# A change to a kernel

A Trainium2 kernel in Tile. Each change is traced through the code before it is run; then its result is given, and at the end why.

## The inputs

From the reference program:

~~~python
D_MODEL = 1024
BATCH = 1
SEQ = 256
DEPTH = 2
HEAD_DIM = 64
N_HEADS_MOBA = 6
N_HEADS_MLA = 4
N_HEADS_FOX = 6
MOBA_BLOCK = 256
MOBA_TOPK = 3
MOBA_Q_BLOCK = 32
Q_BLOCK = 128
MLA_Q_RANK = 256
MLA_KV_RANK = 128
MLA_NOPE_DIM = 64
MLA_ROPE_DIM = 32
MLA_V_DIM = 64
MLA_QK_DIM = MLA_NOPE_DIM + MLA_ROPE_DIM
ROPE_THETA = 10000.0
T5_BUCKETS = 32
T5_MAX_DIST = 1024
D_FF = 2816
CONV_WIDTH = 3
NORM_EPS = 1e-6
NEG_INF = -1e30
W_MOBA = N_HEADS_MOBA * HEAD_DIM
W_MLA = N_HEADS_MLA * MLA_V_DIM
W_FOX = N_HEADS_FOX * HEAD_DIM
MIX_WIDTH = W_MOBA + W_MLA + W_FOX
PROJ_SIZES = (W_MOBA, W_MOBA, W_MOBA, MLA_Q_RANK, MLA_KV_RANK, MLA_ROPE_DIM, W_FOX, W_FOX, W_FOX, N_HEADS_FOX)
PROJ_COLS = sum(PROJ_SIZES)
kernel_name = "hymba_moba_mla_fox_convffn"
_drawn_inputs = setup_inputs
def setup_inputs(seed: int = 0) -> dict:
    key = jax.random.key(seed)
    ks = jax.random.split(key, 20)
    f32 = jnp.float32
    def nrm(k, shape, fan_in):
        return jax.random.normal(k, shape, f32) * (fan_in ** -0.5)
    def gain(k, shape):
        return 1.0 + 0.1 * jax.random.normal(k, shape, f32)
    L = DEPTH
    return {
        "x": jax.random.normal(ks[0], (BATCH, SEQ, D_MODEL), f32),
        "rel_bias": 0.5 * jax.random.normal(ks[1], (T5_BUCKETS, N_HEADS_MOBA), f32),
        "ln_mix_pre": gain(ks[2], (L, D_MODEL)),
        "ln_mix_post": gain(ks[3], (L, D_MODEL)),
        "ln_ffn_pre": gain(ks[4], (L, D_MODEL)),
        "ln_ffn_post": gain(ks[5], (L, D_MODEL)),
        "w_in": nrm(ks[6], (L, D_MODEL, PROJ_COLS), D_MODEL),
        "b_f": 2.0 + 0.5 * jax.random.normal(ks[7], (L, N_HEADS_FOX), f32),
        "q_norm": gain(ks[8], (L, MLA_Q_RANK)),
        "kv_norm": gain(ks[9], (L, MLA_KV_RANK)),
        "w_uq": nrm(ks[10], (L, MLA_Q_RANK, N_HEADS_MLA * MLA_QK_DIM), MLA_Q_RANK),
        "w_ukv": nrm(ks[11], (L, MLA_KV_RANK, N_HEADS_MLA * (MLA_NOPE_DIM + MLA_V_DIM)), MLA_KV_RANK),
        "w_o": nrm(ks[12], (L, MIX_WIDTH, D_MODEL), MIX_WIDTH),
        "w_up": nrm(ks[13], (L, D_MODEL, 2 * D_FF), D_MODEL),
        "conv_w": nrm(ks[14], (L, CONV_WIDTH, 2 * D_FF), CONV_WIDTH),
        "conv_b": 0.01 * jax.random.normal(ks[15], (L, 2 * D_FF), f32),
        "w_down": nrm(ks[16], (L, D_FF, D_MODEL), D_FF),
    }
def setup_inputs(seed=0):
    import zlib
    import numpy as np
    out = dict(_drawn_inputs(seed))
    spreads = {}
    factors = {'conv_b': 4.448}
    for name, (base, spread) in spreads.items():
        noise = np.random.default_rng([zlib.crc32(name.encode()), seed]).standard_normal(out[name].shape)
        drawn = base * np.exp(spread * noise) if base else spread * noise
        out[name] = __import__('jax').numpy.asarray(drawn.astype(out[name].dtype))
    for name, factor in factors.items():
        out[name] = (out[name] * factor).astype(out[name].dtype)
    return out
~~~

## The kernel

This version passes the check below.

~~~python
import math
from contextlib import ExitStack
import numpy as np
import concourse.bass as bass
import concourse.tile as tile
from concourse import mybir
from concourse._compat import with_exitstack
F32 = mybir.dt.float32
F32R = mybir.dt.float32r
AF = mybir.ActivationFunctionType
ALU = mybir.AluOpType
AX = mybir.AxisListType
D = 1024
S = 256
L = 2
HA, HB, HC = 6, 4, 6
PCOLS = 2726
FF = 2816
NJ = FF // 128
EXP_SET, GELU_SET = "natural_log_exp_and_others", "gelu_apprx_tanh_and_others"
NI = NJ // 2
AHEAD = 6
WBUFS = 8
RBUFS = 5
SKEW = 4
EPS = 1e-6
NEG = -1e30
QK = 96
C_U, C_M, C_R = 0, 128, 384
C_W = C_R + 2 * 96
def _consts():
    d = np.zeros((128, 256 + C_W), np.float32)
    c = d[:, 256:]
    p = np.arange(128)
    d[p, p] = 1.0
    c[:, C_U:C_U + 128] = (p[:, None] <= p[None, :])
    d[p, 128 + 127 - p] = 1.0
    j = np.arange(256)
    c[:, C_M:C_M + 256] = np.where(j[None, :] <= p[:, None] + 128, 0.0, NEG)
    inv = (np.float32(10000.0) ** (-np.arange(16, dtype=np.float32) / np.float32(16))).astype(np.float32)
    ang = np.arange(S, dtype=np.float32)[:, None] * inv[None, :]
    cos, sin = np.cos(ang).astype(np.float32), np.sin(ang).astype(np.float32)
    s = np.float32(QK ** -0.5)
    for t in range(2):
        r = slice(t * 128, (t + 1) * 128)
        tab = np.concatenate([cos[r], cos[r], sin[r], cos[r] * s, cos[r] * s, sin[r] * s], axis=1)
        c[:, C_R + t * 96:C_R + (t + 1) * 96] = tab
    n = np.arange(S)
    large = 16 + (np.log(np.maximum(n, 1).astype(np.float32) / np.float32(16))
                  / np.float32(math.log(64)) * np.float32(16)).astype(np.int32)
    bucket = np.where(n < 16, n, np.minimum(large, 31))
    oh = np.zeros((32, 256), np.float32)
    oh[bucket[255 - n], n] = 1.0
    return d, oh
@with_exitstack
def kernel_body(ctx: ExitStack, tc: tile.TileContext, x, rel_bias, ln_mix_pre, ln_mix_post,
                             ln_ffn_pre, ln_ffn_post, w_in, b_f, q_norm, kv_norm, w_uq, w_ukv, w_o,
                             w_up, conv_w, conv_b, w_down, cst_d, oh_d, out):
    nc = tc.nc
    pool = lambda n, b, **k: ctx.enter_context(tc.tile_pool(name=n, bufs=b, **k))
    const = pool("const", 1)
    raw = pool("raw", RBUFS)
    wpool = pool("wpool", WBUFS)
    xtp = pool("xtp", 2)
    q4 = pool("q4", 7)
    lay = pool("lay", 1)
    work = pool("work", 2)
    small = pool("small", 4)
    wk_p = pool("wkp", 8, space=bass.MemoryType.PSUM)
    drm = pool("drm", 1, space=bass.MemoryType.DRAM)
    def wk():
        return wk_p.tile([128, 512], F32, name="wk")
    def acc():
        return [wk(), wk()]
    def t2(shape, dt=F32):
        return work.tile(shape, dt, name="t2", bufs=4)
    def bcast(ap, n):
        return bass.AP(tensor=ap.tensor, offset=ap.offset, ap=[[0, 128], [1, n]])
    def feat_pair():
        xx = xtp.tile([128, 8, 2, S], F32R, name="xx")
        return xx[:, :, 0, :], xx[:, :, 1, :]
    def both(ah, k):
        a = ah[:, k, :]
        p = [list(v) for v in a.ap]
        p[-1][1] = 2 * S
        return bass.AP(tensor=a.tensor, offset=a.offset, ap=p)
    def tok(t):
        return slice(t * 128, t * 128 + 128)
    xt = [const.tile([128, D], F32, name=f"x{t}") for t in range(2)]
    x_v = x.rearrange("b (t p) d -> (b t) p d", p=128)
    cst = const.tile([128, C_W], F32, name="cst")
    ident = const.tile([128, 128], F32, name="ident")
    def gain(ap):
        g = lay.tile([128, D], F32, name="gain", bufs=2)
        nc.sync.dma_start(g, bcast(ap, D))
        return g
    ctx.enter_context(tc.manual_schedule())
    g0 = work.tile([128, D], F32, name="g0", tag="scr", bufs=2)
    nc.gpsimd.memset(g0, 0.0)
    oh = work.tile([32, 256 + HA], F32, name="oh", tag="pr", bufs=4)
    for c in (slice(0, 512), slice(512, 1024)):
        nc.sync.dma_start(xt[0][:, c], x_v[0][:, c])
    nc.scalar.dma_start(ident, cst_d[:, 0:128])
    nc.scalar.dma_start(g0[0:1, :], ln_mix_pre[0:1])
    ones = work.tile([128, 128], F32, name="ones", tag="pr", bufs=4)
    nc.vector.memset(ones, 0.0)
    nc.vector.memset(ones[0:1, :], 1.0)
    warm = t2([128, 512])
    nc.vector.memset(warm, 0.0)
    mhalf = const.tile([128, 1], F32, name="mhalf")
    nc.vector.memset(mhalf, -0.5)
    epsb = const.tile([128, 1], F32, name="epsb")
    nc.vector.memset(epsb, EPS)
    umat = cst[:, C_U:C_U + 128]
    onec = const.tile([128, 1], F32, name="onec")
    nc.vector.memset(onec, 1.0)
    onem = onec.to_broadcast([128, 128])
    mask = cst[:, C_M:C_M + 256]
    wps = wk()
    nc.tensor.matmul(wps, ones, warm, start=True, stop=True)
    gps0 = acc()
    for i in range(2):
        nc.tensor.matmul(gps0[i], ones, g0[:, 512 * i:512 * i + 512], start=True, stop=True)
    def plan():
        for l in range(L):
            wi = w_in[l].rearrange("(k p) c -> p k c", p=128)
            def nat_slabs(nm, c0, n):
                for h in range(4):
                    yield (l, nm, h), (wi[:, 2 * h:2 * h + 2, c0:c0 + n], (2, n))
            def qk_slabs(nm, c0):
                for i in range(6):
                    k = 4 * (i % 2)
                    yield (l, nm, i), (wi[:, k:k + 4, c0 + 256 * (i // 2):c0 + 256 * (i // 2) + 256], (4, 256))
            yield from nat_slabs("c", 1152, 416)
            yield from nat_slabs("v", 768, 384)
            qa_ = list(qk_slabs("qa", 0))
            yield from qa_[:2]
            yield (l, "uq", 0), (w_uq[l].rearrange("(k p) c -> p k c", p=128), (2, 384))
            yield (l, "uk", 0), (w_ukv[l], (512,))
            yield from qa_[2:]
            yield from nat_slabs("f", 2336, 390)
            yield from qk_slabs("qc", 1568)
            wo = w_o[l].rearrange("(k p) c -> k p c", p=128)
            for i in range(8):
                yield (l, "o", i), (wo[i], (1024,))
            wu = w_up[l].rearrange("(k p) c -> p k c", p=128)
            wd = w_down[l].rearrange("(k p) c -> k p c", p=128)
            for i in range(NI + 1):
                if i < 2:
                    for h in range(4):
                        yield (l, "gu", 4 * i + h), ([wu[:, 2 * h:2 * h + 2, c0 + 256 * i:c0 + 256 * i + 256]
                                                      for c0 in (0, FF)], (2, 2, 256))
                elif i < NI:
                    for nm, c0 in (("g", 0), ("u", FF)):
                        for h in range(2):
                            yield (l, nm, 2 * i + h), (wu[:, 4 * h:4 * h + 4, c0 + 256 * i:c0 + 256 * i + 256],
                                                       (4, 256))
                if i:
                    for a in range(2):
                        yield (l, "d", 2 * i - 2 + a), (wd[2 * i - 2 + a], (1024,))
    slabs = list(plan())
    index = {k: i for i, (k, _) in enumerate(slabs)}
    loaded = {}
    nxt = [0]
    staged = []
    nxd = [0]
    done = [0]
    left = [{"d": 4}.get(k[1], 2) for k, _ in slabs]
    hold = [False]
    def shaped(t, shp):
        v = t[:, :int(np.prod(shp))]
        if len(shp) == 3:
            return v.rearrange("p (a g b) -> p a g b", g=shp[1], b=shp[2])
        return v if len(shp) == 1 else v.rearrange("p (a b) -> p a b", b=shp[-1])
    def fetch(upto=10 ** 6, eng=None):
        while nxd[0] < min(nxt[0] + RBUFS, len(slabs), upto):
            _, (src, shp) = slabs[nxd[0]]
            nxd[0] += 1
            st = raw.tile([128, 1024], F32, name="st")
            if len(shp) == 3:
                for g in range(2):
                    nc.sync.dma_start(shaped(st, shp)[:, :, g, :], src[g])
            else:
                (eng or nc.sync).dma_start(shaped(st, shp), src)
            staged.append(st)
    lows = []
    def hi_next():
        key, (_, shp) = slabs[nxt[0]]
        nxt[0] += 1
        n = int(np.prod(shp))
        st = staged.pop(0)
        h = wpool.tile([128, 1024], F32R, name="wh")
        lo = wpool.tile([128, 1024], F32R, name="wl")
        nc.scalar.activation(h[:, :n], st[:, :n], AF.Copy)
        lows.append((h, lo, st, n))
        loaded[key] = (shaped(h, shp), shaped(lo, shp))
    def lo_next():
        if lows:
            h, lo, st, n = lows.pop(0)
            nc.vector.tensor_tensor(lo[:, :n], st[:, :n], h[:, :n].bitcast(F32), op=ALU.subtract)
    def split_next():
        hi_next()
        lo_next()
    def split_last():
        hi_next()
        lo_next()
    def convert(upto):
        fetch()
        while lows:
            lo_next()
        while nxt[0] <= min(upto, len(slabs) - 1) and nxt[0] - done[0] < WBUFS:
            split_next()
            fetch()
    def slab(key):
        i = index[key]
        convert(i if hold[0] else i + AHEAD)
        assert key in loaded, key
        left[i] -= 1
        done[0] += left[i] == 0
        return loaded[key]
    def mm3(o, stat, mov, start, stop):
        nc.tensor.matmul(o, stat[0], mov[0], start=start, stop=False)
        nc.tensor.matmul(o, stat[0], mov[1], start=False, stop=False)
        nc.tensor.matmul(o, stat[1], mov[0], start=False, stop=stop)
    def mm3s(o, pairs, start, stop):
        n = len(pairs)
        for i, (stat, mov) in enumerate(pairs):
            nc.tensor.matmul(o, stat[0], mov[0], start=start and i == 0, stop=False)
            nc.tensor.matmul(o, stat[0], mov[1], start=False, stop=False)
        for i, (stat, mov) in enumerate(pairs):
            nc.tensor.matmul(o, stat[1], mov[0], start=False, stop=stop and i == n - 1)
    def split(src, dh, dl):
        nc.scalar.activation(dh, src, AF.Copy)
        nc.vector.tensor_tensor(dl, src, dh.bitcast(F32), op=ALU.subtract)
    def rstd(ms):
        r = small.tile([128, 1], F32, name="r")
        nc.gpsimd.tensor_tensor(r, ms, epsb, op=ALU.add)
        nc.gpsimd.tensor_tensor(r, r, mhalf, op=ALU.pow)
        return r
    HALF = (slice(0, 512), slice(512, 1024))
    def rstd2(src, then=None):
        junk = work.tile([128, 512], mybir.dt.bfloat16, name="junk", bufs=1)
        ms = small.tile([128, 2], F32, name="ms")
        r = small.tile([128, 2], F32, name="r")
        for i in range(2):
            nc.scalar.activation(junk, src[i], AF.Square, scale=1.0 / 32, accum_out=ms[:, i:i + 1])
            if i == 0 and then is not None:
                then()
        def fin():
            nc.gpsimd.tensor_tensor(r[:, 0:1], ms[:, 0:1], epsb, op=ALU.add)
            nc.gpsimd.tensor_tensor(r[:, 1:2], r[:, 0:1], ms[:, 1:2], op=ALU.add)
            nc.gpsimd.tensor_tensor(r[:, 0:1], r[:, 1:2], mhalf, op=ALU.pow)
            return r[:, 0:1]
        return fin
    def scr():
        return work.tile([128, D], F32, name="scr", bufs=2)
    def prenorm(t, g, then=None, mid=None):
        fin = rstd2([xt[t][:, c] for c in HALF], then)
        if mid is not None:
            mid()
        r = fin()
        hn = scr()
        for i in range(2):
            nc.vector.scalar_tensor_tensor(hn[:, HALF[i]], xt[t][:, HALF[i]], r, g[i], op0=ALU.mult, op1=ALU.mult)
        return hn
    def to_feat(t, hn, xh, xl):
        for q in range(2):
            ps = wk().rearrange("p (c f) -> p c f", c=4)
            for c in range(4):
                nc.tensor.transpose(ps[:, c, :], hn[:, (4 * q + c) * 128:(4 * q + c + 1) * 128], ident)
            s = (slice(None), slice(4 * q, 4 * q + 4), tok(t))
            split(ps, xh[s], xl[s])
    def postnorm(t, a, g, dst=None, mid=None):
        fin = rstd2(a)
        y = scr()
        for i in (0, 1):
            nc.vector.tensor_tensor(y[:, HALF[i]], a[i], g[:, HALF[i]], op=ALU.mult)
        if mid is not None:
            mid()
        r = fin()
        for c in HALF:
            nc.vector.scalar_tensor_tensor(xt[t][:, c], y[:, c], r, xt[t][:, c], op0=ALU.mult, op1=ALU.add)
            if dst is not None:
                nc.sync.dma_start(dst[:, c], xt[t][:, c])
    def halves(g):
        return [g[:, c] for c in HALF]
    wbias = const.tile([128, HA, S], F32, name="wbias")
    hk = []
    def bias_loads():
        nc.gpsimd.dma_start(oh[:, :256], oh_d)
        nc.gpsimd.dma_start(oh[:, 256:], rel_bias)
    def bias_start():
        ps = wk()
        nc.tensor.matmul(ps[:HA, :256], oh[:, 256:], oh[:, :256], start=True, stop=True)
        rr = work.tile([HA, 384], F32, name="rr", tag="pr", bufs=4)
        nc.vector.memset(rr[:, 256:], NEG)
        nc.vector.tensor_copy(rr[:, :256], ps[:HA, :256])
        sd = drm.tile([HA, 384], F32, name="sd")
        nc.gpsimd.dma_start(sd, rr)
        jm = work.tile([128, 128], F32, name="jm", tag="pr", bufs=4)
        nc.gpsimd.dma_start(jm, cst_d[:, 128:256])
        hk.append(xtp.tile([128, HA, S], F32, name="hk", tag="xx"))
        nc.gpsimd.dma_start(hk[0], bass.AP(tensor=sd.tensor, offset=sd.offset, ap=[[1, 128], [384, HA], [1, S]]))
        hk.append(jm)
    def bias_end():
        for i in range(3):
            ps = wk()
            nc.tensor.matmul(ps, hk[1], hk[0][:, 2 * i:2 * i + 2, :].rearrange("p a b -> p (a b)"),
                             start=True, stop=True)
            nc.scalar.activation(wbias[:, 2 * i:2 * i + 2, :].rearrange("p a b -> p (a b)"), ps, AF.Copy)
    act_set = nc.scalar.preload_act_table_set
    out_v = out.rearrange("b (t p) d -> (b t) p d", p=128)
    identr = const.tile([6, 6], F32R, name="identr")
    hn_next = [None, None]
    for l in range(L):
        lc = lay.tile([128, 390], F32, name="lc")
        if l == 0:
            xh, xl = feat_pair()
        else:
            xh, xl = nx
        vs = [q4.tile([128, 1024], F32, name="q4") for _ in range(2)]
        qs = [q4.tile([128, 4, S], F32, name="q4") for _ in range(2)]
        def vtile(kind, t, h):
            if kind == "a":
                return vs[0][:, t * 384 + h * 64:t * 384 + h * 64 + 64]
            if kind == "c":
                return vs[1][:, t * 384 + h * 64:t * 384 + h * 64 + 64]
            return vs[t][:, 768 + h * 64:768 + h * 64 + 64]
        def feat(i):
            return qs[i // 4][:, i % 4, :]
        def nat_piece(ps, nm, t, n, h):
            wh, wl = slab((l, nm, h))
            mm3s(ps[:, :n], [((xh[:, 2 * h + k, tok(t)], xl[:, 2 * h + k, tok(t)]), (wh[:, k, :], wl[:, k, :]))
                             for k in range(2)], h == 0, h == 3)
        def nat(nm, t, n):
            ps = wk()
            for h in range(4):
                nat_piece(ps, nm, t, n, h)
            return ps
        cT_ = lay.tile([128, 2, 3, S], F32R, name="cT", tag="b6")
        cT = [cT_[:, 0], cT_[:, 1]]
        kr = lay.tile([128, 2, 32], F32, name="kr")
        sp = lay.tile([128, 2, 6], F32, name="sp")
        def rope(dst, src, tab, nh):
            cs = tab[:, None, 0:32].to_broadcast([128, nh, 32])
            sn = tab[:, None, 32:48].to_broadcast([128, nh, 16])
            a = work.tile([128, 2, HB, 32], F32, name="rp", tag="junk", bufs=1)[:, :, :nh, :]
            nc.vector.tensor_tensor(a[:, 1, :, 0:16], src[:, :, 16:32], sn, op=ALU.mult)
            nc.vector.tensor_tensor(a[:, 1, :, 16:32], src[:, :, 0:16], sn, op=ALU.mult)
            nc.vector.tensor_tensor(a[:, 0], src, cs, op=ALU.mult)
            nc.vector.tensor_tensor(dst[:, :, 0:16], a[:, 0, :, 0:16], a[:, 1, :, 0:16], op=ALU.subtract)
            nc.vector.tensor_tensor(dst[:, :, 16:32], a[:, 0, :, 16:32], a[:, 1, :, 16:32], op=ALU.add)
        def c_norm(t, ps):
            sq = t2([128, 384])
            cn = t2([128, 384])
            for o, n in ((0, 256), (256, 128)):
                ms = small.tile([128, 1], F32, name="ms")
                nc.scalar.activation(sq[:, o:o + n], ps[:, o:o + n], AF.Square, scale=n ** -0.5, accum_out=ms)
                r = rstd(ms)
                nc.vector.scalar_tensor_tensor(cn[:, o:o + n], ps[:, o:o + n], r, lc[:, o:o + n],
                                               op0=ALU.mult, op1=ALU.mult)
            rope(kr[:, t:t + 1, :], ps[:, None, 384:416], cst[:, C_R + 96 * t:C_R + 96 * t + 48], 1)
            return cn
        def c_feat(t, cn):
            pt = wk()
            for c in range(3):
                nc.tensor.transpose(pt[:, c * 128:c * 128 + 128], cn[:, c * 128:c * 128 + 128], ident)
            split(pt[:, :384].rearrange("p (c f) -> p c f", c=3), cT[0][:, :, tok(t)], cT[1][:, :, tok(t)])
        def f_end(t, ps):
            z = small.tile([128, 6], F32, name="z")
            nc.vector.tensor_tensor(z, ps[:, 384:390], lc[:, 384:390], op=ALU.add)
            nc.scalar.activation(vs[1][:, t * 384:t * 384 + 384], ps[:, :384], AF.Copy)
            az = small.tile([128, 6], F32, name="az")
            nc.vector.scalar_tensor_tensor(az, z, -1.0, z, op0=ALU.mult, op1=ALU.max)
            e = small.tile([128, 6], F32, name="e")
            nc.scalar.activation(e, az, AF.Exp, scale=-1.0)
            u = small.tile([128, 6], F32, name="u")
            nc.vector.tensor_scalar(u, e, 1.0, None, op0=ALU.add)
            lg = small.tile([128, 6], F32, name="lg")
            nc.scalar.activation(lg, u, AF.Ln)
            nc.vector.scalar_tensor_tensor(e, u, -1.0, e, op0=ALU.add, op1=ALU.subtract)
            nc.vector.tensor_tensor(lg, lg, e, op=ALU.subtract)
            nc.vector.tensor_scalar(z, z, -1.0, 0.0, op0=ALU.mult, op1=ALU.max)
            nc.vector.tensor_tensor(sp[:, t, :], z, lg, op=ALU.add)
        def proj(o, nm, i, a, k0, ah, al):
            wh, wl = slab((l, nm, 2 * i + k0 // 4))
            c = slice(a * 128, a * 128 + 128)
            mm3s(o, [((wh[:, k % 4, c], wl[:, k % 4, c]), (ah[:, k, :], al[:, k, :])) for k in range(k0, k0 + 4)],
                 k0 == 0, k0 == 4)
        def qk_end(i, ps, base):
            for a in range(2):
                f = 2 * i + a
                nc.scalar.activation(feat(base + f), ps[:, a, :], AF.Copy, scale=0.125 if f < 3 else 1.0)
        def qk_group(nm, i, base):
            ps = wk().rearrange("p (a b) -> p a b", a=2)
            for a in range(2):
                for k0 in (0, 4):
                    proj(ps[:, a, :], nm, i, a, k0, xh, xl)
            qk_end(i, ps, base)
        qbk = []
        qk_nat = {}
        def mla_up(t):
            uqh, uql = slab((l, "uq", 0))
            ukh, ukl = slab((l, "uk", 0))
            s_ = float(np.float32(QK ** -0.5))
            ps = wk()
            for k in range(2):
                mm3(ps[:, :384], (cT[0][:, k, tok(t)], cT[1][:, k, tok(t)]), (uqh[:, k, :], uql[:, k, :]),
                    k == 0, k == 1)
            pq = ps[:, :384].rearrange("p (h e) -> p h e", e=QK)
            qn = t2([128, HB, QK])
            nc.scalar.activation(qn[:, :, :64], pq[:, :, :64], AF.Copy, scale=s_)
            rope(qn[:, :, 64:], pq[:, :, 64:], cst[:, C_R + 96 * t + 48:C_R + 96 * t + 96], HB)
            pk_ = wk()
            mm3(pk_, (cT[0][:, 2, tok(t)], cT[1][:, 2, tok(t)]), (ukh, ukl), True, True)
            pk = pk_.rearrange("p (h e) -> p h e", e=128)
            kn = t2([128, HB, QK])
            nc.scalar.activation(kn[:, :, :64], pk[:, :, :64], AF.Copy)
            nc.vector.tensor_copy(kn[:, :, 64:], kr[:, t:t + 1, :].to_broadcast([128, HB, 32]))
            nc.scalar.activation(vs[t][:, 768:].rearrange("p (h e) -> p h e", e=64), pk[:, :, 64:], AF.Copy)
            qk_nat[t] = (qn, kn)
        def mla_feat(t):
            for src, dst in zip(qk_nat[t], qbk):
                pt = wk()
                for h in range(HB):
                    nc.tensor.transpose(pt[:QK, h * 128:h * 128 + 128], src[:, h, :], ident)
                nc.scalar.activation(dst[:QK, :, tok(t)], pt[:QK].rearrange("p (h q) -> p h q", h=HB), AF.Copy)
        nb = []
        fx = {}
        def fox_sum():
            gps = wk()
            nc.tensor.matmul(gps[:6, 16:144], sp[:, 0, :], umat, start=True, stop=True)
            nc.tensor.matmul(gps[:6, 144:272], sp[:, 0, :], onem, start=True, stop=False)
            nc.tensor.matmul(gps[:6, 144:272], sp[:, 1, :], umat, start=False, stop=True)
            nc.tensor.matmul(gps[:, 0:6], umat, sp[:, 0, :], start=True, stop=True)
            nc.tensor.matmul(gps[:, 6:12], onem, sp[:, 0, :], start=True, stop=False)
            nc.tensor.matmul(gps[:, 6:12], umat, sp[:, 1, :], start=False, stop=True)
            gr = t2([6, 2, S], F32R)
            split(gps[:6, 16:272], gr[:, 0, :], gr[:, 1, :])
            g = lay.tile([128, 12], F32, name="g")
            nc.vector.tensor_copy(g, gps[:, :12])
            fx["g"], fx["gr"] = g, gr
            nb.extend(lay.tile([128, HC, 128 * (t + 1)], F32, name=f"nb{t}", tag=("b3", "b6")[t]) for t in range(2))
        def fox_bias(i):
            g, gr = fx["g"], fx["gr"]
            ps = wk().rearrange("p (a b) -> p a b", a=2)
            for a in range(2):
                sel = identr[:, 2 * i + a:2 * i + a + 1].to_broadcast([6, 128])
                nc.tensor.matmul(ps[:, a, :], sel, gr[:, 0, :], start=True, stop=False)
                nc.tensor.matmul(ps[:, a, :], sel, gr[:, 1, :], start=False, stop=True)
            for a in range(2):
                h = 2 * i + a
                for t in range(2):
                    n = 128 * (t + 1)
                    nc.vector.scalar_tensor_tensor(nb[t][:, h, :], ps[:, a, :n], g[:, 6 * t + h:6 * t + h + 1],
                                                   mask[:, 256 - n:], op0=ALU.subtract, op1=ALU.add)
        def pair_qk(hds):
            scs = [wk() for _ in hds]
            for t in range(2):
                for (q, k, _, _, _), sc in zip(hds, scs):
                    if t == 0:
                        nc.tensor.matmul(sc[:, :128], q[:, :128], k[:, :128], start=True, stop=True)
                    else:
                        nc.tensor.matmul(sc[:, 128:384], q[:, 128:], k, start=True, stop=True)
            return scs
        RG = (slice(0, 128), slice(128, 384))
        def softmax_exp(hds, scs):
            res = []
            for hd, sc in zip(hds, scs):
                nm = small.tile([128, 2], F32, name="nm")
                sm = small.tile([128, 2], F32, name="sm")
                pr = work.tile([128, 384], F32, name="pr", bufs=4)
                for t in range(2):
                    nc.vector.tensor_tensor_reduce(out=pr[:, RG[t]], in0=sc[:, RG[t]], in1=hd[2][t], scale=-1.0,
                                                   scalar=3.0e38, op0=ALU.add, op1=ALU.min,
                                                   accum_out=nm[:, t:t + 1])
                    nc.scalar.activation(pr[:, RG[t]], pr[:, RG[t]], AF.Exp, scale=-1.0,
                                         bias=nm[:, t:t + 1], accum_out=sm[:, t:t + 1])
                res.append((pr, sm))
            return res
        def softmax_div(res):
            for pr, sm in res:
                ri = small.tile([128, 2], F32, name="ri")
                nc.vector.reciprocal(ri, sm)
                for t in range(2):
                    nc.vector.tensor_scalar(pr[:, RG[t]], pr[:, RG[t]], ri[:, t:t + 1], None, op0=ALU.mult)
            return [pr for pr, _ in res]
        def pair_t(prs):
            out = []
            for pr in prs:
                pT = wk()
                for kb in range(3):
                    nc.tensor.transpose(pT[:, kb * 128:kb * 128 + 128], pr[:, kb * 128:kb * 128 + 128], ident)
                pS = work.tile([128, 384], F32, name="pS", bufs=2)
                nc.scalar.activation(pS, pT[:, :384], AF.Copy)
                out.append(pS)
            return out
        def pair_pv(hds, pSs, o):
            for (_, _, _, v, r), pS in zip(hds, pSs):
                nc.tensor.matmul(o[r, :], v[0], pS[:, :256], start=True, stop=False)
            for (_, _, _, v, r), pS in zip(hds, pSs):
                nc.tensor.matmul(o[r, 128:], v[1], pS[:, 256:], start=False, stop=True)
        def heads():
            for h in range(HA):
                r = slice(64 * (h % 2), 64 * (h % 2) + 64)
                yield (lambda h=h, r=r: (feat(h // 2)[r], feat(3 + h // 2)[r], [wbias[:, h, 128:], wbias[:, h, :]],
                                         [vtile("a", t, h) for t in range(2)], r))
            for h in range(HB):
                r = slice(64 * (h % 2), 64 * (h % 2) + 64)
                yield (lambda h=h, r=r: (qbk[0][:QK, h, :], qbk[1][:QK, h, :], [mask[:, 128:], mask],
                                         [vtile("b", t, h) for t in range(2)], r))
            for h in range(HC):
                r = slice(64 * (h % 2), 64 * (h % 2) + 64)
                yield (lambda h=h, r=r: (feat(6 + h // 2)[r], feat(9 + h // 2)[r], [nb[0][:, h, :], nb[1][:, h, :]],
                                         [vtile("c", t, h) for t in range(2)], r))
        def small_loads():
            nc.sync.dma_start(lc[:, :256], bcast(q_norm[l], 256))
            nc.sync.dma_start(lc[:, 256:384], bcast(kv_norm[l], 128))
            nc.sync.dma_start(lc[:, 384:390], bcast(b_f[l], 6))
        if l == 0:
            act_set(EXP_SET)
            fetch(1)
            hn = [prenorm(0, gps0, lambda: [nc.scalar.dma_start(xt[1][:, c], x_v[1][:, c]) for c in HALF]), None]
            fetch(2, nc.scalar)
            split_next()
            fetch(4, nc.scalar)
            to_feat(0, hn[0], xh, xl)
        else:
            hn = hn_next
        cps = [wk(), wk()]
        vps = [wk(), wk()]
        def c_piece(t, h):
            nat_piece(cps[t], "c", t, 416, h)
        def v_piece(t, h):
            nat_piece(vps[t], "v", t, 384, h)
        def v_end(t):
            nc.scalar.activation(vs[0][:, 384 * t:384 * t + 384], vps[t][:, :384], AF.Copy)
        if l == 0:
            hold[0] = True
            c_piece(0, 0)
            split_next()
            c_piece(0, 1)
            hn[1] = prenorm(1, gps0)
            split_next()
            bias_loads()
            to_feat(1, hn[1], xh, xl)
            small_loads()
            nc.sync.dma_start(cst[:, C_R:], cst_d[:, 256 + C_R:])
            hold[0] = False
            for t, h in ((1, 0), (1, 1), (0, 2), (1, 2), (0, 3), (1, 3)):
                c_piece(t, h)
            nc.vector.tensor_copy(identr, ident[:6, :6])
            cn = [c_norm(t, cps[t]) for t in range(2)]
            bias_start()
            for h in range(4):
                for t in range(2):
                    v_piece(t, h)
            nc.sync.dma_start(cst[:, :C_R], cst_d[:, 256:256 + C_R])
            v_end(0)
            v_end(1)
            c_feat(0, cn[0])
            c_feat(1, cn[1])
        else:
            small_loads()
            hold[0] = False
            c_piece(0, 0)
            c_piece(0, 1)
            c_piece(0, 2)
            c_piece(0, 3)
            cn0 = c_norm(0, cps[0])
            for h in range(3):
                v_piece(0, h)
            to_feat(1, hn[1], xh, xl)
            v_piece(0, 3)
            v_end(0)
            for h in range(4):
                c_piece(1, h)
            cn1 = c_norm(1, cps[1])
            c_feat(0, cn0)
            for h in range(4):
                v_piece(1, h)
            v_end(1)
            c_feat(1, cn1)
        qk_group("qa", 0, 0)
        mla_up(0)
        mla_up(1)
        qk_group("qa", 1, 0)
        g_post = gain(ln_mix_post[l])
        qbk.extend(q4.tile([128, 4, S], F32, name="q4") for _ in range(2))
        qs.append(q4.tile([128, 4, S], F32, name="q4"))
        mla_feat(0)
        if l == 0:
            bias_end()
        mh, ml = feat_pair()
        fill = []
        def f_fill(t):
            st = {}
            def piece(h):
                if h == 0:
                    st["ps"] = wk()
                nat_piece(st["ps"], "f", t, 390, h)
                if h == 3:
                    f_end(t, st["ps"])
            return [(1.0, lambda h=h: piece(h)) for h in range(4)]
        def q_fill(nm, i, base):
            st = {}
            def piece(a, k0):
                if a == 0 and k0 == 0:
                    st["ps"] = wk().rearrange("p (a b) -> p a b", a=2)
                proj(st["ps"][:, a, :], nm, i, a, k0, xh, xl)
                if a == 1 and k0 == 4:
                    qk_end(i, st["ps"], base)
            return [(1.44, lambda a=a, k0=k0: piece(a, k0)) for a in range(2) for k0 in (0, 4)]
        fill += q_fill("qa", 2, 0) + [(1.05, lambda: mla_feat(1))] + f_fill(0) + f_fill(1) + q_fill("qc", 0, 6) + [(1.0, fox_sum)]
        q2 = q_fill("qc", 1, 6)
        for i in range(3):
            fill += [q2[i]] + [q2[3]] * (i == 2) + [(0.5, lambda i=i: fox_bias(i))]
        wacc = {}
        def wo_piece(t, k):
            if t not in wacc:
                wacc[t] = acc()
            a = wacc[t]
            wh, wl = slab((l, "o", k))
            for n in range(2):
                c = slice(n * 512, n * 512 + 512)
                mm3(a[n], (mh[:, k, tok(t)], ml[:, k, tok(t)]), (wh[:, c], wl[:, c]), k == 0, k == 7)
        def pump(us):
            while fill and us > fill[0][0] / 2:
                c, f = fill.pop(0)
                f()
                us -= c
            return us
        hl = list(heads())
        hd, pr, pS = {}, {}, {}
        def step(n, per, ahead=0.5):
            m = n - 1
            hd[n] = [hl[2 * n](), hl[2 * n + 1]()]
            sc = pair_qk(hd[n])
            if m >= 0:
                pS[m] = pair_t(pr[m])
            e = softmax_exp(hd[n], sc)
            had = pump(min(1.45, per))
            pr[n] = softmax_div(e)
            had = pump(per * ahead - 1.45 + had)
            if m >= 0:
                values(m)
            pump(per * (1 - ahead) + had)
        def values(m):
            o = wk()[:, :256]
            pair_pv(hd[m], pS[m], o)
            split(o, mh[:, m, :], ml[:, m, :])
        step(0, 6.9)
        total = sum(c for c, _ in fill)
        for n in range(1, 5):
            step(n, total / 4)
        pump(1e9)
        g_fpre = gain(ln_ffn_pre[l])
        fill += q_fill("qc", 2, 6)
        step(5, 6.0, 1.0)
        pump(1e9)
        for n, wo in ((6, ((0, 0), (0, 1), (0, 2))), (7, ((0, 3), (0, 4)))):
            fill += [(1.4, lambda t=t, k=k: wo_piece(t, k)) for t, k in wo]
            step(n, 1.4 * len(wo))
            pump(1e9)
        act_set(GELU_SET)
        wo_piece(1, 0)
        pS[7] = pair_t(pr[7])
        wo_piece(0, 5)
        wo_piece(0, 6)
        values(7)
        wo_piece(1, 1)
        wo_piece(0, 7)
        hold[0] = True
        for k in (2, 3):
            wo_piece(1, k)
        lo_next()
        postnorm(0, wacc[0], g_post, mid=hi_next)
        lo_next()
        hn0 = prenorm(0, halves(g_fpre), mid=hi_next)
        for k in (4, 5, 6):
            wo_piece(1, k)
        fh, fl = feat_pair()
        to_feat(0, hn0, fh, fl)
        wo_piece(1, 7)
        lo_next()
        fetch()
        hi_next()
        postnorm(1, wacc[1], g_post, mid=split_last)
        lo_next()
        fetch()
        hn1 = prenorm(1, halves(g_fpre), mid=hi_next)
        lo_next()
        split_next()
        hold[0] = False
        ct = t2([88, 2, 128])
        cw = conv_w[l].rearrange("k (j p) -> (k j) p", p=128)
        nc.sync.dma_start(ct[:, 0, :], cw[0:88])
        nc.sync.dma_start(ct[:44, 1, :], cw[88:132])
        nc.sync.dma_start(ct[44:88, 1, :], conv_b[l].rearrange("(j p) -> j p", p=128))
        cv = lay.tile([128, 176], F32, name="cv")
        def conv_prep():
            ps = wk()
            nc.tensor.transpose(ps[:, 0:88], ct[:, 0, :], ident[:88, :88])
            nc.tensor.transpose(ps[:, 88:176], ct[:, 1, :], ident[:88, :88])
            nc.vector.tensor_copy(cv, ps[:, :176])
        def up_nat(i, t, mid=None):
            ps = wk()
            for h in range(4):
                if mid is not None and h == 3:
                    mid()
                wh, wl = [w.rearrange("p k g c -> p k (g c)") for w in slab((l, "gu", 4 * i + h))]
                mm3s(ps, [((fh[:, 2 * h + k, tok(t)], fl[:, 2 * h + k, tok(t)]), (wh[:, k, :], wl[:, k, :]))
                          for k in range(2)], h == 0, h == 3)
            nc.scalar.activation(un[t][:, i, :], ps, AF.Copy)
        def up_feat(i, us):
            for a in range(2):
                for t in range(2):
                    for g in range(2):
                        nc.tensor.transpose(us[a][:, g, tok(t)], un[t][:, i, 256 * g + 128 * a:256 * g + 128 * a + 128],
                                            ident)
            conv_glu(i, us)
        def up(i, us, parts, mid=None):
            for n, (g, a) in enumerate(parts):
                if mid is not None and n == 2:
                    mid()
                ps = wk()
                c = slice(a * 128, a * 128 + 128)
                for k0 in (0, 4):
                    wh, wl = slab((l, "gu"[g], 2 * i + k0 // 4))
                    for k in range(k0, k0 + 4):
                        nc.tensor.matmul(ps, wh[:, k % 4, c], both(fh, k), start=k == 0, stop=False)
                    for k in range(k0, k0 + 4):
                        nc.tensor.matmul(ps[:, :S], wl[:, k % 4, c], fh[:, k, :], start=False, stop=k == 7)
                if a not in us:
                    us[a] = t2([128, 2, S])
                nc.scalar.activation(us[a][:, g, :], ps[:, S:], AF.Copy)
                nc.vector.tensor_tensor(us[a][:, g, :], ps[:, :S], us[a][:, g, :], op=ALU.add)
        def conv_glu(i, us, parts=(0, 1)):
            if i not in hs:
                hp = q4.tile([128, 2, 2, S], F32R, name="hp", tag="q4")
                hs[i] = [(hp[:, a, 0, :], hp[:, a, 1, :]) for a in range(2)]
            ys, ges = {}, {}
            for a in parts:
                j = 2 * i + a
                y = t2([128, 2, S])
                for g in range(2):
                    cj = 22 * g + j
                    nc.scalar.activation(y[:, g, :], us[a][:, g, :], AF.Identity, scale=cv[:, 88 + cj:89 + cj],
                                         bias=cv[:, 132 + cj:133 + cj])
                ys[a] = y
            for a in parts:
                j = 2 * i + a
                y, u = ys[a], us[a]
                for g in range(2):
                    cj = 22 * g + j
                    nc.vector.scalar_tensor_tensor(y[:, g, 1:], u[:, g, :S - 1], cv[:, 44 + cj:45 + cj],
                                                   y[:, g, 1:], op0=ALU.mult, op1=ALU.add)
                    nc.vector.scalar_tensor_tensor(y[:, g, 2:], u[:, g, :S - 2], cv[:, cj:cj + 1],
                                                   y[:, g, 2:], op0=ALU.mult, op1=ALU.add)
                ge = work.tile([128, S], F32, name="ge", tag="pr", bufs=4)
                nc.scalar.activation(ge, y[:, 0, :], AF.Gelu_apprx_tanh)
                ges[a] = ge
            for a in parts:
                hv = work.tile([128, S], F32, name="hv", tag="pr", bufs=4)
                nc.vector.tensor_tensor(hv, ges[a], ys[a][:, 1, :], op=ALU.mult)
                split(hv, *hs[i][a])
        ac = []
        hs = {}
        def down(i, t, ns=(0, 1)):
            for n in ns:
                c = slice(n * 512, n * 512 + 512)
                for a in range(2):
                    j = 2 * i + a
                    wh, wl = slab((l, "d", j))
                    mm3(ac[t][n], (hs[i][a][0][:, tok(t)], hs[i][a][1][:, tok(t)]), (wh[:, c], wl[:, c]),
                        j == 0, j == NJ - 1)
        un = [q4.tile([128, 2, 512], F32, name="un", tag="q4") for _ in range(2)]
        def feat_us():
            return [wk().rearrange("p (a b) -> p a b", a=2) for _ in range(2)]
        up_nat(0, 0)
        up_nat(1, 0, mid=lambda: to_feat(1, hn1, fh, fl))
        up_nat(0, 1)
        conv_prep()
        up_nat(1, 1)
        up_feat(0, feat_us())
        late = []
        last = l == L - 1
        for i in range(2, NI):
            us = {}
            if i < NI - 1:
                up(i, us, ((0, 0), (0, 1), (1, 0), (1, 1)), (lambda: up_feat(1, feat_us())) if i == 2 else None)
                conv_glu(i, us)
            else:
                for a in range(2):
                    up(i, us, ((0, a), (1, a)))
                    conv_glu(i, us, (a,))
                if not last:
                    act_set(EXP_SET)
            if i == 2:
                ac.extend(acc() for _ in range(2))
            if i == 4:
                g_fpost = gain(ln_ffn_post[l])
            if i == 5 and not last:
                g_pre = gain(ln_mix_pre[l + 1])
            for j in ((0, 1) if i == 2 else (i - 1,)):
                down(j, 0)
                if j >= NI - SKEW:
                    late.append(j)
                else:
                    down(j, 1)
        down(late.pop(0), 1)
        down(NI - 1, 0)
        late.append(NI - 1)
        hold[0] = True
        postnorm(0, ac[0], g_fpost, out_v[0] if last else None)
        if not last:
            hn_next[0] = prenorm(0, halves(g_pre))
        down(late.pop(0), 1)
        for n in range(2):
            for j in late:
                if n and j == NI - 1 and not last:
                    xh, xl = feat_pair()
                    to_feat(0, hn_next[0], xh, xl)
                    nx = [xh, xl]
                down(j, 1, (n,))
        if not last:
            convert(index[(l + 1, "c", 3)])
        def two():
            fetch()
            if not last:
                hi_next()
                hi_next()
                lo_next()
        postnorm(1, ac[1], g_fpost, out_v[1] if last else None, mid=two)
        if not last:
            lo_next()
            hn_next[1] = prenorm(1, halves(g_pre), mid=two)
            lo_next()
_INS = ['x', 'rel_bias', 'ln_mix_pre', 'ln_mix_post', 'ln_ffn_pre', 'ln_ffn_post', 'w_in', 'b_f', 'q_norm',
        'kv_norm', 'w_uq', 'w_ukv', 'w_o', 'w_up', 'conv_w', 'conv_b', 'w_down']
_OUTS = [((1, 256, 1024), 'float32')]
def kernel(**inputs):
    import concourse.bacc as _bacc
    import concourse.tile as _tile
    from concourse.bass_utils import run_bass_kernel_spmd as _run
    nc = _bacc.Bacc("TRN2", target_bir_lowering=False, num_devices=1)
    arrays, args = {}, []
    cst, oh = _consts()
    data = {n: inputs[n] for n in _INS}
    data["cst"], data["oh"] = cst, oh
    for name, a in data.items():
        a = np.ascontiguousarray(np.asarray(a))
        arrays[f"in_{name}_dram"] = a
        args.append(nc.dram_tensor(f"in_{name}_dram", a.shape, mybir.dt.from_np(a.dtype), kind="ExternalInput").ap())
    for i, (shape, dtype) in enumerate(_OUTS):
        args.append(nc.dram_tensor(f"out_{i}_dram", shape, mybir.dt.from_np(np.dtype(dtype)),
                                   kind="ExternalOutput").ap())
    with _tile.TileContext(nc) as tc:
        kernel_body(tc, *args)
    r = _run(nc, [arrays], core_ids=[0])
    return r.results[0]["out_0_dram"]
~~~

## The check

Each version is built for the chip and then run in the instruction-level simulator with its race detector on. The run must end, and the outputs must be finite and agree with the reference within bounds. A version can fail by a data race, a semaphore race, a deadlock, NaN or inf, wrong values, a read of memory that it has not written, or a refusal by the build. The simulator fills memory that was never written with NaN and refuses most reads of bytes that still belong to an earlier tile. Tile gives a tile its slot at its first write; tiles of one tag take their slots in the order in which the code first writes them, while other ready work may be reordered; a deadlock over slots is found when the kernel is built. The race detector takes semaphore waits and drains, with what follows from them, as order. Queue order serves between TensorE's matmuls and transposes, except in the row-tile case below; on another engine it does not order a compute instruction's write after an earlier compute instruction's read, whatever the distance. It also counts as data races, when nothing orders them, two engines on one PSUM bank and 32-partition quadrant, reads included; two matmuls from different row tiles of one tiling mode into one bank and quadrant; and two Pool instructions in which different Q7 cores both read or both write the same 16 partitions, the cores being counted from each operand's start partition. A wait on an engine's compute instruction covers its earlier compute instructions. Most reads of SBUF or PSUM bytes last written under another tensor's name are refused, padding included.

## Change 1, to the kernel above

~~~diff
--- before.py
+++ after.py
@@ -184,13 +184,20 @@
                 (eng or nc.sync).dma_start(shaped(st, shp), src)
             staged.append(st)
     lows = []
+    extra = {}
+    apart = set()
     def hi_next():
         key, (_, shp) = slabs[nxt[0]]
         nxt[0] += 1
         n = int(np.prod(shp))
         st = staged.pop(0)
-        h = wpool.tile([128, 1024], F32R, name="wh")
-        lo = wpool.tile([128, 1024], F32R, name="wl")
+        if key in extra:
+            h, lo = extra.pop(key)
+            apart.add(key)
+            done[0] += 1
+        else:
+            h = wpool.tile([128, 1024], F32R, name="wh")
+            lo = wpool.tile([128, 1024], F32R, name="wl")
         nc.scalar.activation(h[:, :n], st[:, :n], AF.Copy)
         lows.append((h, lo, st, n))
         loaded[key] = (shaped(h, shp), shaped(lo, shp))
@@ -199,9 +206,6 @@
             h, lo, st, n = lows.pop(0)
             nc.vector.tensor_tensor(lo[:, :n], st[:, :n], h[:, :n].bitcast(F32), op=ALU.subtract)
     def split_next():
-        hi_next()
-        lo_next()
-    def split_last():
         hi_next()
         lo_next()
     def convert(upto):
@@ -216,7 +220,7 @@
         convert(i if hold[0] else i + AHEAD)
         assert key in loaded, key
         left[i] -= 1
-        done[0] += left[i] == 0
+        done[0] += left[i] == 0 and key not in apart
         return loaded[key]
     def mm3(o, stat, mov, start, stop):
         nc.tensor.matmul(o, stat[0], mov[0], start=start, stop=False)
@@ -313,8 +317,8 @@
     identr = const.tile([6, 6], F32R, name="identr")
     hn_next = [None, None]
     for l in range(L):
-        lc = lay.tile([128, 390], F32, name="lc")
         if l == 0:
+            lc = lay.tile([128, 390], F32, name="lc")
             xh, xl = feat_pair()
         else:
             xh, xl = nx
@@ -513,7 +517,7 @@
                 r = slice(64 * (h % 2), 64 * (h % 2) + 64)
                 yield (lambda h=h, r=r: (feat(6 + h // 2)[r], feat(9 + h // 2)[r], [nb[0][:, h, :], nb[1][:, h, :]],
                                          [vtile("c", t, h) for t in range(2)], r))
-        def small_loads():
+        def small_loads(l):
             nc.sync.dma_start(lc[:, :256], bcast(q_norm[l], 256))
             nc.sync.dma_start(lc[:, 256:384], bcast(kv_norm[l], 128))
             nc.sync.dma_start(lc[:, 384:390], bcast(b_f[l], 6))
@@ -544,7 +548,7 @@
             split_next()
             bias_loads()
             to_feat(1, hn[1], xh, xl)
-            small_loads()
+            small_loads(0)
             nc.sync.dma_start(cst[:, C_R:], cst_d[:, 256 + C_R:])
             hold[0] = False
             for t, h in ((1, 0), (1, 1), (0, 2), (1, 2), (0, 3), (1, 3)):
@@ -561,7 +565,6 @@
             c_feat(0, cn[0])
             c_feat(1, cn[1])
         else:
-            small_loads()
             hold[0] = False
             c_piece(0, 0)
             c_piece(0, 1)
@@ -685,12 +688,17 @@
         lo_next()
         fetch()
         hi_next()
-        postnorm(1, wacc[1], g_post, mid=split_last)
+        def three():
+            hi_next()
+            lo_next()
+            fetch()
+            hi_next()
+        postnorm(1, wacc[1], g_post, mid=three)
+        lo_next()
         lo_next()
         fetch()
         hn1 = prenorm(1, halves(g_fpre), mid=hi_next)
         lo_next()
-        split_next()
         hold[0] = False
         ct = t2([88, 2, 128])
         cw = conv_w[l].rearrange("k (j p) -> (k j) p", p=128)
@@ -798,6 +806,14 @@
                     act_set(EXP_SET)
             if i == 2:
                 ac.extend(acc() for _ in range(2))
+            if i == 6:
+                ex = xtp.tile([128, 8, 2, S], F32R, name="xx").rearrange("p a b c -> p (a b c)")
+                for j in range(2):
+                    extra[(l, "d", 2 * (NI - SKEW) + j)] = [ex[:, 2048 * j + 1024 * n:2048 * j + 1024 * n + 1024]
+                                                            for n in range(2)]
+                if not last:
+                    lc = lay.tile([128, 390], F32, name="lc")
+                    small_loads(l + 1)
             if i == 4:
                 g_fpost = gain(ln_ffn_post[l])
             if i == 5 and not last:
@@ -812,9 +828,12 @@
         down(NI - 1, 0)
         late.append(NI - 1)
         hold[0] = True
-        postnorm(0, ac[0], g_fpost, out_v[0] if last else None)
+        fetch()
+        postnorm(0, ac[0], g_fpost, out_v[0] if last else None, mid=None if last else hi_next)
         if not last:
-            hn_next[0] = prenorm(0, halves(g_pre))
+            lo_next()
+            hn_next[0] = prenorm(0, halves(g_pre), mid=hi_next)
+            lo_next()
         down(late.pop(0), 1)
         for n in range(2):
             for j in late:
@@ -824,17 +843,19 @@
                     nx = [xh, xl]
                 down(j, 1, (n,))
         if not last:
-            convert(index[(l + 1, "c", 3)])
+            fetch()
+            split_next()
+            hi_next()
         def two():
             fetch()
-            if not last:
-                hi_next()
-                hi_next()
-                lo_next()
-        postnorm(1, ac[1], g_fpost, out_v[1] if last else None, mid=two)
+            lo_next()
+            hi_next()
+            hi_next()
+        postnorm(1, ac[1], g_fpost, out_v[1] if last else None, mid=None if last else two)
         if not last:
             lo_next()
-            hn_next[1] = prenorm(1, halves(g_pre), mid=two)
+            lo_next()
+            hn_next[1] = prenorm(1, halves(g_pre), mid=hi_next)
             lo_next()
 _INS = ['x', 'rel_bias', 'ln_mix_pre', 'ln_mix_post', 'ln_ffn_pre', 'ln_ffn_post', 'w_in', 'b_f', 'q_norm',
         'kv_norm', 'w_uq', 'w_ukv', 'w_o', 'w_up', 'conv_w', 'conv_b', 'w_down']
~~~

### Trace

1. The hunks in order.
- `extra`/`apart` in `hi_next`: two slabs may take slices of another tile instead of `wh`/`wl`; `done` rises at once.
- `split_last` is removed.
- `slab`: no second count for `apart` keys.
- `lc` is made at the loop top only for l=0.
- `small_loads(l)` takes the layer as argument; the layer-1 call moves to i==6 of layer 0.
- FFN entry: `three` replaces `split_last`, and the later `split_next` goes.
- i==6: `ex`, a [128,8,2,256] tile in tag `xx`, is registered for d14 and d15.
- Layer end: `hi_next` in the mids of postnorm(0) and prenorm(0); `convert` is replaced by `fetch`, `split_next`, `hi_next`; `two` is reordered; prenorm(1) gets `mid=hi_next`.

2. Is `extra` registered before d14 is converted? The keys are 2*(11-4)+j, so 14 and 15. Plan order is i=6: g12,g13,u12,u13,d10,d11; i=7: g14,g15,u14,u15,d12,d13; i=8: g16,g17,u16,u17,d14,d15. Up(6) ends at u13, and `i + AHEAD` reaches u15. Registration comes next, before `down(5, ..)`, whose d11+6 reaches d13. So d14 comes after registration.

3. Shapes of `ex`: 8*2*256 = 4096 elements; the slices are 0..1024, 1024..2048, 2048..3072 and 3072..4096. `h[:, :n]` with n=1024 fits, and the dtype is F32R like `wh`. Each slice is written whole by the activation or the subtract before `down(7, ..)` reads it.

4. Tag `xx`, two slots. Layer 0 has xh, hk, mh, fh, ex, next xh. mh already needs hk's slot while xh lives, so slots come from a free pool, not by rotation. ex takes mh's slot, whose last read is `wo_piece(1, 7)`. The next xh is first written in the late loop; fh's last read is in up(10), so that slot is free. ex's last read is `down(7, 1)`, before layer 1's mh. This closes.

5. `lc`: `small_loads(l + 1)` at i==6 writes a new tile of a one-slot tag. The old readers are `c_norm` and `f_end`, both well before the FFN. The closures read the variable of the enclosing function, so layer 1 reads the new tile, filled from `q_norm[1]`, `kv_norm[1]`, `b_f[1]`. Columns 0..390 are all written.

6. FFN entry count, with W = `nxt - done`. After `wo_piece(0, 7)` W is 8: o2..o7, gu0, gu1. wo(1,2) and wo(1,3) bring 6; gu2 and gu3 bring 8; wo(1,4..7) bring 4. Then gu4, in `three` gu5 and gu6, and gu7 in prenorm(1): 8. The old code also reached gu7 and 8. Lows: gu4's is issued in `three`, gu5 and gu6 by the two `lo_next`, gu7 after. None is lost.

7. `three` calls `fetch()` while gu5's `lo` is not yet issued, so one `st` DMA needs a slot released by a later instruction. The old `convert`, with `fetch()` before `while lows`, already did so after prenorm(0)'s `hi_next`. The waiting queue is sync and the releasing subtract is on vector, which waits only for earlier work that does not need that DMA. No cycle.

8. Layer end: what is W when `hold[0] = True`? At `down(9, 0)`, slab(d19) calls `convert(d19 + 6)`, which may reach layer 1's c3. d14 and d15 are outside `wpool`. Live there: d16..d21, six, so the guard `< WBUFS` admits c0 and c1. W = 8. `down(7, 1)` frees nothing in wpool (`key not in apart`); `down(10, 0)` frees nothing because t=1 is owed. So W = 8 with nxt at c2.

9. postnorm(0)'s mid `hi_next` converts c2 with no guard: a ninth `wh` against eight slots. prenorm(0)'s takes c3, the tenth. The slots come from d16 and d17, last read in `down(8, 1)`, traced after both. Is this a cycle? Those matmuls need hs[8] and ac[1], whose ACT work is earlier, and PE waits for nothing behind c2. ACT stalls until they finish, then goes on. Across engines this wait can be met, provided the builder lets PE run ahead.

10. Continue the count. After the late loop all d slabs are free: c0,c1,c2,c3, W = 4. `split_next` v0: 5. `hi_next` v1: 6. `two`: v2, v3: 8. prenorm(1) with `mid=hi_next`: qa0, W = 9. The old code ran 2+2+2 conversions from the same c2, ending at v3 with exactly 8. The new code makes 7.

11. Who frees a slot for qa0? Live are c0..c3 and v0..v3, each with `left` 2. Their t=0 reads come in `c_piece(0, h)` and `v_piece(0, h)`. Each slab's last read is the t=1 one; the earliest is `c_piece(1, 0)`, reading `xh[:, .., tok(1)]`. Those columns are written by `to_feat(1, hn[1], xh, xl)`, through `split`, whose first instruction is `nc.scalar.activation(dh, src, AF.Copy)`. That activation is on ACT, traced after qa0's `nc.scalar.activation(h[:, :n], ..)`.

12. The loop: ACT at qa0 waits for a `wh` slot; the slot waits for PE's `c_piece(1, 0)`; that waits for to_feat(1)'s ACT copy; the copy stands behind qa0 on ACT. The Trainium skill describes ScalarE's queue as strict FIFO, so nothing passes at run time. The vector queue is stuck too: `lo_next()` for qa0 precedes c_norm(0)'s vector work.

13. Could the builder place to_feat(1)'s copy ahead of qa0's? The body enters `tc.manual_schedule()`, which points to code order per engine; its implementation is not printed. If ready ACT and vector work were freely moved up, qa0 would merely start late and the loop would vanish. Step 7 shows only that another engine may go ahead, not ACT past ACT.

14. Remaining: in the last layer the mids are None, so `hi_next` never pops an empty `staged`. Before postnorm(0) `fetch()` keeps c2..v2 staged, so every pop has an entry. There are no new operand kinds and no new PSUM use.

15. Weighing: the extra slabs, the `lc` move and the FFN entry close. The forecast fault is the ninth live `wh` in layer 0's last prenorm, whose slot can be freed only by matmuls fed by a later ACT copy. It is certain if ACT keeps code order, and would be found as a slot deadlock in the build. The doubt is only the builder's freedom to reorder.

Verdict before the run: it deadlocks (chance of passing: 24 in 100).

### Result

The version deadlocked.

~~~text
DeadlockException: Deadlock detected!
Tile wh_3546 (needed by I-3548, InstActivation from kernel.py::201) is waiting for a slot of tag 'wh' (without tag= or offset=, a tile's tag is its name) of pool 'wpool' (bufs=8); all of that tag's slots are held by wh_3349, wh_3379, wh_3429, wh_3443, wh_3508, wh_3512, wh_3528, wh_3531.
Tile st_3571 (needed by I-3572, InstDMACopy from kernel.py::184) is waiting for a slot of tag 'st' (without tag= or offset=, a tile's tag is its name) of pool 'raw' (bufs=5); all of that tag's slots are held by st_3455, st_3523, st_3525, st_3567, st_3569.
If the tiles on a line above must be live at the same time, raise bufs= for their tag or give some of them another tag.
  line 879, in kernel: with _tile.TileContext(nc) as tc:
~~~

## Trying a fix

Steps 10 to 12 found it: wh_3546 is qa0, requested by prenorm(1)'s `mid=hi_next`; its eight holders are c0..c3 and v0..v3. st_3571 likely only follows, waiting for a staged slab behind qa0. The repair must stop this layer end at v3.

~~~diff
--- before.py
+++ after.py
@@ -856,6 +856,5 @@
             lo_next()
             lo_next()
-            hn_next[1] = prenorm(1, halves(g_pre), mid=hi_next)
-            lo_next()
+            hn_next[1] = prenorm(1, halves(g_pre))
 _INS = ['x', 'rel_bias', 'ln_mix_pre', 'ln_mix_post', 'ln_ffn_pre', 'ln_ffn_post', 'w_in', 'b_f', 'q_norm',
         'kv_norm', 'w_uq', 'w_ukv', 'w_o', 'w_up', 'conv_w', 'conv_b', 'w_down']
~~~

Six unguarded conversions remain after c1, ending at v3 with eight live. Layer 1's guarded `convert` then takes qa0 only once `c_piece(1, 0)` has released c0, after to_feat(1) is issued. Both pending subtracts are issued before prenorm(1), so `lows` is empty and the dropped `lo_next()` loses nothing. The holder list shows that c2 and c3 obtained slots. The remaining risk is a fault in layer 1's `lc` or `ex` use that the deadlock hid; both lifetimes appear closed. Chance of passing: 88 in 100.

The patched version passed the check.

The run confirms that with qa0's early conversion gone the layer end builds and both layers agree with the reference; the `lc` and `ex` lifetimes hold in it too. The patched version was not run on a chip. The patch cures the fault. The slot that st_3571 waited for is the one of qa0's own staged slab, which only qa0's conversion and subtract would free; the try placed it behind qa0. The patch gives up the overlap of qa0's conversion with prenorm(1). Dropping prenorm(0)'s `mid=hi_next` instead would also end the count at v3. The other hunks were not tested alone.

## Why change 1 failed

A direct `hi_next` bypasses the guard `nxt[0] - done[0] < WBUFS`, so the code itself must make sure that a slot asked for beyond the eighth can be freed while the asking conversion waits. Before the change `convert` and two calls of `two` made six conversions from c2 and ended with eight live. The change makes seven, and the slot for the seventh, qa0, is freed only by matmuls fed by a later ACT copy. That ACT work keeps code order under `manual_schedule()` is inferred, since its implementation is not printed, and the deadlock agrees with it.

On a chip. The build stops while the instructions are being ordered, so no program exists and nothing reaches a chip.

The trace in hindsight. The forecast was right. Steps 10 to 12 decided it, and they hold.

Step 13 left open whether the builder might reorder ACT work; the result settles that it did not move the copy ahead. Step 9's wait of c2 for `down(8, 1)` is harmless, as the trace said: the patched version keeps that `hi_next` and prenorm(0)'s. It also keeps step 7's `fetch()` in `three`, so that closes as well.

To carry over. When a change adds direct conversions that bypass a guard on live slots, count the live tiles at each one. For any beyond `bufs`, check that the read freeing a slot does not depend, directly or through other engines, on the waiting write or on an instruction that must come after it, such as one later in code order on the same engine where that engine keeps code order, as under `manual_schedule()`.
